# A change to a kernel

A Trainium2 kernel in raw Bass. Each change is traced through the code before it is run; then its result is given, and at the end why.

## The inputs

From the reference program:

~~~python
D_MODEL = 1024
BATCH = 1
SEQ = 1024
DEPTH = 2
N_MIXERS = 3
D_FF = 4 * D_MODEL
NORM_EPS = 1e-6
ROPE_THETA = 10000.0
OUT_SCALE = 0.5
RET_HEADS = 4
RET_DK = D_MODEL // RET_HEADS
RET_DV = 2 * RET_DK
RET_QK = RET_HEADS * RET_DK
RET_V = RET_HEADS * RET_DV
RET_CHUNK = 128
SWA_HEADS = 16
SWA_KV_HEADS = 4
SWA_HEAD_DIM = D_MODEL // SWA_HEADS
SWA_GROUP = SWA_HEADS // SWA_KV_HEADS
SWA_WINDOW = 128
GDN_QK_HEADS = 8
GDN_V_HEADS = 16
GDN_HEAD_DIM = 128
GDN_QK = GDN_QK_HEADS * GDN_HEAD_DIM
GDN_V = GDN_V_HEADS * GDN_HEAD_DIM
GDN_CONV_DIM = 2 * GDN_QK + GDN_V
GDN_CONV = 4
GDN_CHUNK = 64
N_RET = (DEPTH + N_MIXERS - 1) // N_MIXERS
N_SWA = (DEPTH + N_MIXERS - 2) // N_MIXERS
N_GDN = (DEPTH + N_MIXERS - 3) // N_MIXERS
kernel_name = "hybrid_retention_swa_gdn_trunk"
~~~

The reference program's inputs, by name, type and shape:

~~~text
x: float32 [1, 1024, 1024]
positions: int32 [1, 1024]
norm_mix: float32 [2, 1024]
norm_mlp: float32 [2, 1024]
w_up: float32 [2, 1024, 4096]
w_down: float32 [2, 4096, 1024]
ret_w_in: float32 [1, 1024, 6144]
ret_w_out: float32 [1, 2048, 1024]
swa_w_in: float32 [1, 1024, 1536]
swa_q_gain: float32 [1, 64]
swa_k_gain: float32 [1, 64]
swa_sinks: float32 [1, 16]
swa_w_out: float32 [1, 1024, 1024]
gdn_w_in: float32 [0, 1024, 6176]
gdn_conv_w: float32 [0, 4, 4096]
gdn_a_log: float32 [0, 16]
gdn_dt_bias: float32 [0, 16]
gdn_out_gain: float32 [0, 128]
gdn_w_out: float32 [0, 2048, 1024]
~~~

## The kernel

This version passes the check below. Parts that the changes do not touch are left out, as marked.

~~~python
import math
from contextlib import ExitStack
import concourse.bass as bass
from concourse import mybir
F32 = mybir.dt.float32
F32R = mybir.dt.float32r
I32 = mybir.dt.int32
ALU = mybir.AluOpType
ACT = mybir.ActivationFunctionType
AX = mybir.AxisListType
P = 128
D = 1024
S = 1024
KT = D // P
TT = S // P
# ... lines 16 to 25 left out
SW_HEADS = 16
SW_KV = 4
SW_DH = 64
SW_GQ = (SW_HEADS // SW_KV) * SW_DH
SW_COLS = SW_GQ + 2 * SW_DH
SW_NH = SW_GQ // SW_DH + 1
THETA = 10000.0
RET_GROUPS = HEADS * DV // 256
MLP_GROUPS = D_FF // 256
RET_PIECES = 12
SW_PIECES = 8
PC_OUT = RET_PIECES * HEADS
PC_M0 = PC_OUT + 4 * RET_GROUPS
PC_SW = PC_M0 + 4 * MLP_GROUPS
PC_M1 = PC_SW + SW_PIECES * SW_KV
DG_M0 = RET_GROUPS
DG_SW = DG_M0 + MLP_GROUPS
DG_M1 = DG_SW + SW_KV
RSQ = 9
# ... lines 45 to 50 left out
NU = TT + 3
ROUND = 12582912.0
def wait(eng, sem, value):
    if isinstance(value, int) and value <= 0:
        return
    eng.wait_ge(sem, value)
def trunk(nc, x_in, positions, norm_mix, norm_mlp, w_up, w_down, ret_in, ret_out, sw_in, q_gain,
          k_gain, sinks, sw_out, c_ident, c_causal, c_mask, c_head, c_freq, c_freq_row, out, y_dram):
    ctx = ExitStack()
    with ctx:
        def sb(name, shape, dt=F32, stack=ctx):
            return stack.enter_context(nc.sbuf_tensor(name, shape, dt))
        def sem(name):
            return ctx.enter_context(nc.semaphore(name))
# ... lines 65 to 69 left out
        gain_b = sb("gain_b", [P, D])
        raw = sb("raw", [P, RING, PIECE])
        xn = sb("xn", [P, 2, D])
# ... lines 73 to 109 left out
        yn, y, yT, rope_u = xn[:, 0, 0:DV], xn[:, 0, DV:D], xn[:, 1, 0:DV], xn[:, 1, DV:D]
# ... lines 111 to 114 left out
        with ExitStack() as later:
# ... lines 116 to 131 left out
            with ExitStack() as s:
                ws_hi = sb("ws_hi", [P, KT, SW_COLS], F32R, s)
                ws_lo = sb("ws_lo", [P, KT, SW_COLS], F32R, s)
                kr = sb("kr", [P, 3, SW_DH], F32, s)
# ... lines 136 to 139 left out
                vp_hi = sb("vp_hi", [P, 9 * SW_DH], F32R, s)
                vp_lo = sb("vp_lo", [P, 9 * SW_DH], F32R, s)
# ... lines 142 to 145 left out
                qkgain = sb("qkgain", [P, SW_NH, SW_DH], F32, s)
                sink_b = sb("sink_b", [P, SW_HEADS], F32, s)
                swmask = sb("swmask", [P, 4, P], F32, s)
# ... lines 149 to 151 left out
                hss = sb("hss", [P, SW_NH], F32, s)
                hvar = sb("hvar", [P, SW_NH], F32, s)
                hrs = sb("hrs", [P, SW_NH], F32, s)
                htmp = sb("htmp", [P, SW_NH], F32, s)
                smax = sb("smax", [P, 4], F32, s)
                nmax = sb("nmax", [P, 4], F32, s)
                sdif = sb("sdif", [P, 4], F32, s)
                ssum = sb("ssum", [P, 4], F32, s)
                esink = sb("esink", [P, 4], F32, s)
                den = sb("den", [P, 4], F32, s)
                rden = sb("rden", [P, 4], F32, s)
# ... lines 163 to 172 stand in the diff
        BD = (0, 1, 2, 3)
        BV, BG, BK, BSC, BO, BST, BY = 0, 1, 2, 3, 4, 5, 7
        SA, SB, SS, SP_, SO = 0, 1, 2, 4, 6
        BDS = (7, 1)
        raw_in = [sem(f"raw_in{i}") for i in range(RING)]
        const_in = sem("const_in")
        passed = {"SP": sem("sp_passed"), "DVE": sem("dve_passed")}
        gain_in = sem("gain_in")
# ... lines 181 to 187 left out
        n_gained = sem("n_gained")
        n0_gained = sem("n0_gained")
# ... lines 190 to 192 left out
        n_tr = sem("n_tr")
        n_hi = sem("n_hi")
        n_lo = sem("n_lo")
        tab = sem("tab")
        tab_act = sem("tab_act")
# ... lines 198 to 229 left out
        x_add = sem("x_add")
        up_mm = sem("up_mm")
        relu_s = sem("relu_s")
        sqr_s = sem("sqr_s")
        a_hi_s = sem("a_hi_s")
# ... lines 235 to 240 stand in the diff
        sw_vhi = sem("sw_vhi")
        sw_vlo = sem("sw_vlo")
        sw_var = sem("sw_var")
        sw_rsq = sem("sw_rsq")
        sw_norm = sem("sw_norm")
# ... lines 246 to 266 left out
        def apart(eng):
            eng.sem_inc(passed[eng.engine.name], 1)
        def arrived(eng, m0, i, per, j, dmas=1):
            eng.wait_ge(raw_in[j % RING], 16 * (m0 // RING + j // RING + 1) + 16 * (per // RING) * i)
# ... lines 271 to 287 left out
        def rsqrt(dve, count, base, a, r, t, meanwhile=()):
            todo = list(meanwhile)
            each = -(-len(todo) // (RSQ - 1)) if todo else 0
            def step(k, ins):
                ins.then_inc(count, 1)
                for work in todo[each * k:each * (k + 1)]:
                    work()
                dve.wait_ge(count, base + k + 1)
            step(0, dve.tensor_scalar(r.bitcast(I32), a.bitcast(I32), 1, None, ALU.logical_shift_right))
            step(1, dve.tensor_scalar(r.bitcast(I32), r.bitcast(I32), -1.0, float(0x5F3759DF), ALU.mult, ALU.add))
            step(2, dve.scalar_tensor_tensor(t, r, -0.5, r, ALU.mult, ALU.mult))
            step(3, dve.tensor_tensor(t, t, a, ALU.mult))
            step(4, dve.scalar_tensor_tensor(r, t, 1.5, r, ALU.add, ALU.mult))
            c = math.sqrt(3 / 8)
            step(5, dve.scalar_tensor_tensor(t, r, c, r, ALU.mult, ALU.mult))
            step(6, dve.tensor_tensor(t, t, a, ALU.mult))
            step(7, dve.scalar_tensor_tensor(t, t, -10 / 8 / c, t, ALU.add, ALU.mult))
            step(8, dve.scalar_tensor_tensor(r, t, 15 / 8, r, ALU.add, ALU.mult))
        def product(pe, bank, pairs, halfway=None):
# ... lines 307 to 314 left out
        def xslot(n, t):
            if n == 0:
                return (xn[:, 0, :], xn[:, 1, :], state[:].rearrange("p a b -> p (a b)"), cosr[:])[t % 4]
            if n < 3:
                return xn[:, t % 2, :]
            return (relu_t, sqr_t)[t % 2][:].rearrange("p a b -> p (a b)")
        def tr_bank(n, t, q):
            return ((6, 7), (2, 3))[t % 2][q] if n == 0 else BT[n][q]
        def norm_sq(act, n, t, x_ready):
            k = TT * n + t
            x_ready(t)
            wait(act, n_sq, k)
            to = ps[:, 4:6, :] if n < 3 else squares[:].rearrange("p (a b) -> p a b", b=HALF)
            act.activation(to, x[:, t, :].rearrange("p (a b) -> p a b", b=HALF), ACT.Square,
                           accum_out=ss[:, t:t + 1]).then_inc(n_sq, 1)
        def norm_hi(act, n, t):
            for q in range(2):
                act.wait_ge(n_tr, 2 * (TT * n + t) + q + 1)
                act.activation(hT_hi[:, 4 * q:4 * q + 4, t * P:(t + 1) * P],
                               ps[:, tr_bank(n, t, q), :].rearrange("p (k n) -> p k n", n=P), ACT.Copy).then_inc(n_hi, 1)
        def norm_scale(act, n, t):
            act.wait_ge(n_rsq, RSQ * ((TT * n + t) // 2 + 1))
            if n == 0:
                act.wait_ge(n0_gained, t // 2 + 1)
            else:
                act.wait_ge(n_gained, TT * (n - 1) + t + 1)
            act.activation(xslot(n, t), xslot(n, t), ACT.Copy,
                           scale=rstd[:, t:t + 1]).then_inc(n0_even if n == 0 else n_scaled, 1)
        def norm_act(act, n, u, x_ready):
            if u < TT:
                norm_sq(act, n, u, x_ready)
            if u >= 3:
                norm_hi(act, n, u - 3)
            if 1 <= u <= TT:
                norm_scale(act, n, u - 1)
# ... lines 350 to 355 left out
        def norm_lows(dve, n, t):
            return [lambda q=q: norm_dve_lo(dve, n, t, q) for q in range(2)]
        def norm_rstd(dve, n, t, lows=()):
            k = TT * n + t
            pair = slice(t - 1, t + 1)
            dve.wait_ge(n_sq, k + 1)
            dve.tensor_scalar(var[:, pair], ss[:, pair], 1.0 / D, EPS, ALU.mult, ALU.add).then_inc(n_var, 1)
            dve.wait_ge(n_var, k // 2 + 1)
            work = [lambda: None] * (RSQ - 1)
            work[2:2 + 2 * len(lows):2] = lows
            rsqrt(dve, n_rsq, RSQ * (k // 2), var[:, pair], rstd[:, pair], rtmp[:, pair], work)
        def norm_dve(dve, n, u, behind=()):
            lows = norm_lows(dve, n, u - 3) if u >= 3 else []
            if u < TT and u % 2:
                norm_rstd(dve, n, u, lows)
                lows = []
            for work in lows + list(behind):
                work()
        def norm_pool(pool, n, t, x_ready):
            if t == 0:
# ... lines 376 to 382 stand in the diff
            dve.wait_ge(n_rsq, RSQ * (t // 2 + 1))
            wait(dve, n_tr, 2 * (t - 3))
            dve.scalar_tensor_tensor(xslot(0, t), x[:, t, :], rstd[:, t:t + 1], gain_b[:], ALU.mult,
                                     ALU.mult).then_inc(n0_odd, 1)
        def norm_pe(pe, n, t):
# ... lines 388 to 394 left out
            for q in range(2):
                wait(pe, n_lo, 2 * (t - 2) + q + 1 if n == 0 else 2 * (k - 1) + q + 1)
                for j in range(4):
                    c = (4 * q + j) * P
                    last = pe.transpose(ps[:, tr_bank(n, t, q), j * P:(j + 1) * P], xslot(n, t)[:, c:c + P], ident[:])
                last.then_inc(n_tr, 1)
        def norm_behind(pe, n):
            def done(t):
# ... lines 403 to 408 stand in the diff
            eng.wait_ge(n_lo, 2 * (TT * n + t + 1))
        def load_x(sp, t):
            sp.dma_start(x[:, t, :], x_in[0, t * P:(t + 1) * P, :]).then_inc(x_in_s[t], 16)
        def load_gain(sp, n, row):
# ... lines 413 to 421 stand in the diff
            product(pe, ps[:, banks[(2 * t + c) % nb], :],
                    [(aT_hi[b][:, k, t * P:(t + 1) * P], aT_lo[b][:, k, t * P:(t + 1) * P],
                      wd_hi[b][:, k, c * HALF:(c + 1) * HALF], wd_lo[b][:, k, c * HALF:(c + 1) * HALF])
                     for k in range(2)]).then_inc(down_mm, 1)
        def down_tile(pe, g, t, b=0, banks=BD):
            for c in range(2):
                down_half(pe, g, t, c, b, banks)
        def add_half(dve, g, t, c, banks=BD):
            dve.wait_ge(down_mm, 16 * g + 2 * t + c + 1)
            xs = x[:, t, c * HALF:(c + 1) * HALF]
            dve.tensor_tensor(xs, ps[:, banks[(2 * t + c) % len(banks)], :], xs, ALU.add).then_inc(x_add, 1)
# ... lines 433 to 441 stand in the diff
        def x_final(eng, g):
            return lambda t: eng.wait_ge(x_add, 16 * g + 2 * t + 2)
        def mlp_up(pe, u, i, halfway=None):
            half, f = i // 2, i % 2
            wait(pe, relu_s, 4 * u + i - 1)
# ... lines 447 to 451 left out
        def mlp_pe(pe, g, u0, dg0, pc0, n, tile_done):
            pe.wait_ge(w_lo, pc0 + 4 * g + 2)
            for i in range(4):
                if isinstance(g, int) and g == 0:
# ... lines 456 to 500 left out
        def mlp_pool(pool, g, u0):
            for i in range(4):
# ... lines 503 to 505 left out
                pool.tensor_tensor(sqr_t[:, i % 2, :], relu_t[:, i % 2, :], relu_t[:, i % 2, :], ALU.mult).then_inc(sqr_s, 1)
# ... lines 507 to 533 left out
        def mlp_dve_all(dve, u0, dg0, pc0, last_adds):
            def adds(g):
                for t in range(TT):
                    add_tile(dve, dg0 + g, t)
                    if t == 1:
                        mlp_up_lo(dve, g + 1, pc0)
            mlp_dve(dve, 0, u0, dg0, pc0, lambda: adds(0))
            with dve.Fori(1, MLP_LAST) as g:
                mlp_dve(dve, g, u0, dg0, pc0, lambda: adds(g))
            mlp_dve(dve, MLP_LAST, u0, dg0, pc0, last_adds)
# ... lines 544 to 600 left out
        def chunk_pe(pe, h, n):
            k = NCH * h + n
            cols = slice(n * CH, (n + 1) * CH)
# ... lines 604 to 652 left out
        def chunk_used(eng, h, n):
            if n:
                eng.wait_ge(upd_mm, (NCH - 1) * h + n)
            else:
                wait(eng, o_mm, NCH * h)
# ... lines 658 to 678 left out
        def chunk_act(act, h, n, before_end):
            k = NCH * h + n
            cols = slice(n * CH, (n + 1) * CH)
# ... lines 682 to 720 left out
        def rope_dve(dve, h, i):
            half = i % 2
            cols = slice(half * HALF, (half + 1) * HALF)
# ... lines 724 to 726 left out
            dve.tensor_tensor(kq[:, j, cols], a, cosr[:, cols], ALU.mult).then_inc(rope_mul, 1)
            dve.tensor_tensor(kq[:, j + 1, cols], b, cosr[:, cols], ALU.mult).then_inc(rope_mul, 1)
            wait(dve, rope_add, 8 * h + 2 * i - 1)
            dve.tensor_tensor(rope_t[:], b, sinr[:, cols], ALU.mult).then_inc(rope_mul, 1)
            wait(dve, rope_add, 8 * h + 2 * i)
            dve.tensor_tensor(rope_u, a, sinr[:, cols], ALU.mult).then_inc(rope_mul, 1)
        def rope_pool(pool, h, i):
            cols = slice((i % 2) * HALF, (i % 2 + 1) * HALF)
# ... lines 735 to 739 left out
        def y_pool(pool, h, n):
# ... lines 741 to 744 left out
            pool.tensor_tensor(y, yn, sgate[:], ALU.mult).then_inc(y_s, 1)
        def v_lo_dve(dve, h, n):
            dve.wait_ge(v_hi_s, NCH * h + n + 1)
            dve.scalar_tensor_tensor(v_lo[:], ps[:, BV, :], hc[:, 0:1], v_hi[:].bitcast(F32),
                                     ALU.mult, ALU.subtract).then_inc(v_lo_s, 1)
# ... lines 750 to 752 left out
        def chunk_dve(dve, h, n, before_end):
            k = NCH * h + n
            cols = slice(n * CH, (n + 1) * CH)
# ... lines 756 to 760 left out
            dve.tensor_tensor(sc[:], ps[:, BSC, 0:CH], causal[:], ALU.mult).then_inc(sc_masked, 1)
# ... lines 762 to 774 left out
            dve.tensor_scalar(gvar[:], mv[:, 1:2], hc[:, 2:3], EPS, ALU.mult, ALU.add).then_inc(stats, 1)
            dve.wait_ge(stats, 3 * k + 3)
            more = n < NCH - 1
            def update():
# ... lines 779 to 782 left out
                else:
                    dve.scalar_tensor_tensor(state[:], state[:], hc[:, 3:4], upd, ALU.mult, ALU.add).then_inc(st_upd, 1)
# ... lines 785 to 787 left out
            dve.tensor_tensor(gscale[:], grs[:], hc[:, 1:2], ALU.mult).then_inc(g_scale, 1)
            dve.wait_ge(g_scale, 2 * k + 1)
            dve.scalar_tensor_tensor(gbias[:], mv[:, 0:1], -1.0, gscale[:], ALU.mult, ALU.mult).then_inc(g_scale, 1)
            if more:
# ... lines 792 to 795 left out
                dve.scalar_tensor_tensor(st_lo[:], state[:], hc[:, 3:4], st_hi[:].bitcast(F32),
                                         ALU.mult, ALU.subtract).then_inc(st_lo_s, 1)
        def head_dve(dve, h, last):
# ... lines 799 to 801 left out
            for i in range(4):
                rope_dve(dve, h, i)
                for j in range(2):
                    m = 4 + 2 * i + j
                    if isinstance(h, int) and h == 0 and m == 4:
                        dve.wait_ge(w_lo, 4)
                    hi, lo, jj = (wv_hi, wv_lo, m - 4) if m < 8 else (wqg_hi, wqg_lo, m - 8)
                    split_lo(dve, 0, h, RET_PIECES, m, lo[:, jj, :], hi[:, jj, :])
# ... lines 810 to 818 left out
        def qk_sp(sp, h, js=range(4)):
# ... lines 820 to 848 left out
        def out_act(act, g, b):
            if isinstance(g, int) and g == 0:
                act.wait_ge(g_mm, NCH * HEADS)
            elif isinstance(g, int) and g == 1:
# ... lines 853 to 877 left out
        KC = SW_HEADS * SW_DH
        VC = KC + SW_KV * SW_DH
        def sw_sp_in(sp, g):
            for j in range(2):
                load_piece(sp, PC_SW, g, SW_PIECES, j, sw_w[:, :, bass.ds(SW_GQ * g + j * P, P)], P)
            for j in range(2):
# ... lines 884 to 887 left out
                dst = raw[:, 2 + j, 0:KT * SW_DH].rearrange("p (k n) -> p k n", n=SW_DH)
                sp.dma_start(dst, sw_w[:, :, bass.ds(c + SW_DH * g, SW_DH)]).then_inc(raw_in[2 + j], 16)
# ... lines 890 to 897 left out
        def sw_piece(j):
# ... lines 899 to 901 left out
            if j < 4:
                c = SW_GQ + (j - 2) * SW_DH
                return (raw[:, j, 0:KT * SW_DH].rearrange("p (k n) -> p k n", n=SW_DH),
                        ws_hi[:, :, c:c + SW_DH], ws_lo[:, :, c:c + SW_DH])
# ... lines 906 to 911 left out
        def sw_split_lo(dve, g, j):
            dve.wait_ge(w_hi, PC_SW + SW_PIECES * g + j + 1)
            src, hi, lo = sw_piece(j)
            dve.tensor_tensor(lo, src, hi.bitcast(F32), ALU.subtract).then_inc(w_lo, 1)
        def a_pe(pe, g, t):
            i = TT * g + t
            if t == 0:
                pe.wait_ge(w_lo, PC_SW + SW_PIECES * g + 4)
                if isinstance(g, int) and g == 0:
                    pe.wait_ge(x_add, 16 * DG_SW)
# ... lines 922 to 927 stand in the diff
        def b_pe(pe, g, t):
            i = TT * g + t
            pe.wait_ge(sw_radd, i + 1)
            wait(pe, sw_qlo, 2 * i)
            wait(pe, x_add, 16 * DG_SW + 2 * (i - 2))
            krf = kr[:, :, :].rearrange("p a d -> p (a d)")
            for j in range(2):
                pe.transpose(ps[:, SB, j * P:(j + 1) * P], qr[:, j * P:(j + 1) * P], ident[:])
            pe.transpose(ps[:, SB, 2 * P:3 * P], krf[:, SW_DH:3 * SW_DH], ident[:])
            pe.transpose(ps[:, SB, 3 * P:4 * P], krf[:, 0:2 * SW_DH], ident[:]).then_inc(b_mm, 1)
# ... lines 938 to 953 left out
        def e_pe(pe, g, t):
# ... lines 955 to 957 left out
            if isinstance(g, int) and i == 0:
                hT_ready(pe, 2, TT - 1)
            pairs = []
            for s in range(2):
                vs = t % 4 if t % 2 == s else (t - 1) % 4
                for odd in range(2):
                    c = slice(2 * SW_DH * vs + SW_DH * (1 - odd), 2 * SW_DH * vs + SW_DH * (3 - odd))
                    pairs.append((vp_hi[:, c], vp_lo[:, c], pT_hi[:, s, odd::2, :], pT_lo[:, s, odd::2, :]))
            product(pe, ps[:, SO, 0:2 * P].rearrange("p (j n) -> p j n", n=P), pairs).then_inc(e_mm, 1)
        def f_pe(pe, g, t, c):
# ... lines 968 to 972 left out
            down_half(pe, DG_SW + g, t, c, 0, BDS)
        def v_cols(t):
            c = SW_DH * (2 * (t % 4) + 1)
            return slice(c, c + SW_DH)
        def sq_act(act, g, t):
            i = TT * g + t
# ... lines 979 to 988 stand in the diff
            wait(act, e_mm, i - 2)
            act.activation(vp_hi[:, v_cols(t)], ps[:, SA, SW_GQ + SW_DH:SW_COLS],
                           ACT.Copy).then_inc(sw_vhi, 1)
        def prob_act(act, g, t):
            i = TT * g + t
# ... lines 994 to 1019 left out
        def oT_act(act, g, t):
            i = TT * g + t
            act.wait_ge(e_mm, i + 1)
            wait(act, down_mm, 16 * (DG_SW + g - 1) + 2 * t + 2)
# ... lines 1024 to 1031 left out
                              ALU.subtract).then_inc(sw_qlo, 1)
        def pT_dve(dve, g, t, s):
            i = TT * g + t
            dve.wait_ge(sw_phi, 2 * i + s + 1)
            dve.tensor_tensor(pT_lo[:, s, :, :], ps[:, SP_ + s, :].rearrange("p (j n) -> p j n", n=P),
                              pT_hi[:, s, :, :].bitcast(F32), ALU.subtract).then_inc(sw_plo, 1)
# ... lines 1038 to 1043 stand in the diff
            dve.scalar_tensor_tensor(prob[:, 2 * j:2 * j + 2, :, :].rearrange("p h s n -> p h (s n)"),
                                     ps[:, SS + j, :].rearrange("p (h n) -> p h n", h=2),
                                     SW_DH ** -0.5, mask, ALU.mult, ALU.add).then_inc(sw_masked, 1)
        def max_dve(dve, g, t, j):
            i = TT * g + t
            dve.wait_ge(sw_masked, 2 * i + j + 1)
# ... lines 1050 to 1052 left out
        def sink_dve(dve, g, t, step):
            i = TT * g + t
            if step == 0:
                dve.wait_ge(sw_max, 5 * i + 2)
                dve.tensor_tensor(smax[:], smax[:], sink_b[:, bass.ds(4 * g, 4)], ALU.max).then_inc(sw_max, 1)
            else:
                dve.wait_ge(sw_max, 5 * i + 3)
                dve.tensor_scalar(nmax[:], smax[:], -1.0, None, ALU.mult).then_inc(sw_max, 1)
                dve.tensor_tensor(sdif[:], sink_b[:, bass.ds(4 * g, 4)], smax[:], ALU.subtract).then_inc(sw_max, 1)
        def den_dve(dve, g, t):
            i = TT * g + t
            dve.wait_ge(sw_exp, 5 * (i + 1))
            wait(dve, sw_prob, 2 * i)
# ... lines 1066 to 1076 stand in the diff
            dve.tensor_scalar(hvar[:], hss[:], 1.0 / SW_DH, EPS, ALU.mult, ALU.add).then_inc(sw_var, 1)
        def scale_dve(dve, g, t, meanwhile):
            i = TT * g + t
            dve.wait_ge(sw_var, 2 * i + 2)
            rsqrt(dve, sw_rsq, RSQ * i, hvar[:], hrs[:], htmp[:], meanwhile)
            dve.wait_ge(sw_gain, i + 1)
            dve.tensor_tensor(qkn, qk_raw[:],
# ... lines 1084 to 1089 stand in the diff
        def rope_sw_pool(pool, g, t):
            i = TT * g + t
            h = SW_DH // 2
            nq = SW_NH - 1
            pool.wait_ge(sw_raw, i + 1)
# ... lines 1095 to 1100 stand in the diff
            pool.tensor_tensor(q4, x4[:, 0:nq], coss[:, t, :].unsqueeze(1).unsqueeze(1).to_broadcast([P, nq, 2, h]),
                               ALU.mult)
            pool.tensor_tensor(k3, x4[:, nq], coss[:, t, :].unsqueeze(1).to_broadcast([P, 2, h]),
                               ALU.mult).then_inc(sw_rcos, 1)
            pool.wait_ge(sw_rcos, i + 1)
            pool.wait_ge(sw_rsin, i + 1)
            s4 = rope_s.rearrange("p a (e d) -> p a e d", e=2)
# ... lines 1108 to 1111 left out
        def prob_dve(dve, g, t):
# ... lines 1113 to 1115 left out
            dve.tensor_tensor(half, half, rden[:, 0:2].unsqueeze(2).to_broadcast([P, 2, 2 * P]),
                               ALU.mult).then_inc(sw_prob, 1)
# ... lines 1118 to 1132 left out
        def drain_act(act, s, at):
            ready = x_final(act, DG_M1 - 1)
            if (s, at) == (TT - 1, "pT"):
                act.wait_ge(a_mm, TT * SW_KV)
                for t in range(4):
                    norm_sq(act, 3, t, ready)
            if (s, at) == (TT, "pT"):
                norm_scale(act, 3, 0)
                norm_scale(act, 3, 1)
            if (s, at) == (TT, "oT"):
                norm_hi(act, 3, 0)
            if (s, at) == (TT + 1, "pT"):
                norm_hi(act, 3, 1)
                norm_scale(act, 3, 2)
                norm_sq(act, 3, 4, ready)
            if (s, at) == (TT + 1, "oT"):
                norm_hi(act, 3, 2)
                norm_scale(act, 3, 3)
                norm_sq(act, 3, 5, ready)
                act.wait_ge(e_mm, TT * SW_KV)
                mlp_up_hi(act, 0, PC_M1, (0,))
                norm_hi(act, 3, 3)
                mlp_up_hi(act, 0, PC_M1, (1,))
                norm_scale(act, 3, 4)
                norm_sq(act, 3, 6, ready)
                norm_sq(act, 3, 7, ready)
                norm_hi(act, 3, 4)
                norm_scale(act, 3, 5)
                norm_scale(act, 3, 6)
                norm_hi(act, 3, 5)
                norm_scale(act, 3, 7)
                norm_hi(act, 3, 6)
                norm_hi(act, 3, 7)
        def drain_dve(dve, s, at):
            def lows(*tiles):
                for t in tiles:
                    for low in norm_lows(dve, 3, t):
                        low()
            if (s, at) == (TT - 1, "end"):
                norm_rstd(dve, 3, 1)
            if (s, at) == (TT, "pT"):
                norm_rstd(dve, 3, 3)
            if (s, at) == (TT, "end"):
                lows(0)
            if (s, at) == (TT + 1, "down"):
                lows(1)
            if (s, at) == (TT + 1, "end"):
                lows(2)
                norm_rstd(dve, 3, 5)
                mlp_up_lo(dve, 0, PC_M1, (0,))
                lows(3)
                mlp_up_lo(dve, 0, PC_M1, (1,))
            if (s, at) == (TT + 2, "end"):
                norm_rstd(dve, 3, 7)
                lows(4, 5, 6, 7)
        def sw_steps(which, eng):
            def item(g, s, lag):
                if s - lag >= 0:
                    return (g, s - lag)
                if isinstance(g, int) and g == 0:
                    return None
                return (g - 1, s - lag + TT)
            def run(f, g, s, lag):
                it = item(g, s, lag)
                if it and (s - lag < TT):
# ... lines 1198 to 1207 stand in the diff
                        drain_pe(eng, s, "D")
                    run(lambda *a: f_pe(*a, 0), g, s, 3)
                    run(c_pe, g, s, 1)
                    run(lambda *a: f_pe(*a, 1), g, s, 3)
                    run(e_pe, g, s, 2)
# ... lines 1213 to 1221 stand in the diff
                        for j in range(4, 8):
                            sw_split_hi(eng, g, j)
                    if s == TT - 1 and not last_group:
                        eng.wait_ge(a_mm, TT * (g + 1))
                        for j in range(4):
                            sw_split_hi(eng, g + 1, j)
                    if last_group:
                        drain_act(eng, s, "pT")
                    run(exp_act, g, s, 1)
                    run(oT_act, g, s, 2)
                    if last_group:
                        drain_act(eng, s, "oT")
# ... lines 1234 to 1240 stand in the diff
                    masks = ([lambda j=j: mask_half(eng, *softmax, j) for j in range(2)] +
                             [lambda j=j: max_dve(eng, *softmax, j) for j in range(2)] +
                             [lambda j=j: sink_dve(eng, *softmax, j) for j in range(2)]
                             if softmax and s - 1 < TT else [])
                    if s == TT - 1 and not last_group:
                        splits = [lambda j=j: sw_split_lo(eng, g + 1, j) for j in range(4)]
                        work = lows + splits[:1] + masks[:4] + splits[1:3] + masks[4:] + splits[3:]
                    else:
                        work = lows + masks
# ... lines 1250 to 1256 stand in the diff
                    if s == 2:
                        for j in range(4, 8):
                            sw_split_lo(eng, g, j)
                    down = item(g, s, 3)
                    if down and s - 3 < TT:
                        add_tile(eng, DG_SW + down[0], down[1], BDS)
                    if last_group:
                        drain_dve(eng, s, "down")
                    run(oT_dve, g, s, 2)
                    run(den_dve, g, s, 1)
                    run(prob_dve, g, s, 1)
                    if last_group:
                        drain_dve(eng, s, "end")
                if which == "pool":
                    run(rope_sw_pool, g, s, 0)
                    if last_group and s == TT - 1:
                        for t in range(TT):
                            norm_pool(eng, 3, t, x_final(eng, DG_M1 - 1))
            def group(g, last_group):
                for s in range(TT):
                    step(g, s, last_group)
            group(0, False)
            with eng.Fori(1, SW_KV - 1) as g:
                group(g, False)
# ... lines 1281 to 1288 stand in the diff
                lambda: dve.tensor_scalar(work, work, ROUND, ROUND, ALU.add, ALU.subtract),
                lambda: dve.scalar_tensor_tensor(turn, work, -C1, angle, ALU.mult, ALU.add),
                lambda: dve.scalar_tensor_tensor(turn, work, -C2, turn, ALU.mult, ALU.add),
                lambda: dve.scalar_tensor_tensor(turn, work, -C3, turn, ALU.mult, ALU.add),
                lambda: dve.tensor_scalar(turn, turn, quarter * TWO_PI, PI_IN, ALU.add, ALU.min),
                lambda: dve.tensor_scalar(turn, turn, -PI_IN, None, ALU.max),
            )
            def one(n, step):
                dve.wait_ge(tab, base + n)
                step().then_inc(tab, 1)
            return [lambda n=n, step=step: one(n, step) for n, step in enumerate(steps)]
        @block.sync
        def _(sp):
# ... lines 1302 to 1304 left out
            sp.dma_start(pos_i, positions[0].partition_broadcast(P)).then_inc(pos_in, 16)
# ... lines 1306 to 1330 left out
            mlp_sp_all(sp, 0, PC_M0)
            load_gain(sp, 2, norm_mix[1])
            sw_sp_in(sp, 0)
            sp.wait_ge(a_lo_s, 4 * MLP_GROUPS)
            for a in range(SW_NH - 1):
                sp.dma_start(qkgain[:, a, :], q_gain[0].partition_broadcast(P)).then_inc(sw_const, 16)
            sp.dma_start(qkgain[:, SW_NH - 1, :], k_gain[0].partition_broadcast(P)).then_inc(sw_const, 16)
            sp.dma_start(sink_b[:], sinks[0].partition_broadcast(P)).then_inc(sw_const, 16)
# ... lines 1339 to 1345 stand in the diff
            sw_sp_out(sp, SW_KV - 1)
            load_gain(sp, 3, norm_mlp[1])
            mlp_sp_all(sp, 1, PC_M1)
            for t in range(TT):
                sp.wait_ge(x_add, 16 * (DG_M1 + MLP_LAST) + 2 * t + 2)
# ... lines 1351 to 1353 left out
        def _(act):
            ready = lambda t: act.wait_ge(x_in_s[t], 16)
            weights = lambda j: split_hi(act, 0, 0, RET_PIECES, j, wqg_hi[:, j, :])
            norm_sq(act, 0, 0, ready)
            norm_sq(act, 0, 1, ready)
            norm_sq(act, 0, 2, ready)
            norm_scale(act, 0, 0)
            norm_sq(act, 0, 3, ready)
            norm_hi(act, 0, 0)
            weights(0)
            norm_scale(act, 0, 2)
            norm_hi(act, 0, 1)
            weights(1)
            norm_hi(act, 0, 2)
            norm_hi(act, 0, 3)
            norm_sq(act, 0, 4, ready)
            norm_sq(act, 0, 5, ready)
            norm_sq(act, 0, 6, ready)
            norm_scale(act, 0, 4)
            norm_sq(act, 0, 7, ready)
            norm_hi(act, 0, 4)
            norm_scale(act, 0, 6)
            weights(2)
            norm_hi(act, 0, 5)
            weights(3)
            norm_hi(act, 0, 6)
            norm_hi(act, 0, 7)
            act.wait_ge(tab, 9)
            act.activation(sinr[:], turns, ACT.Sin).then_inc(tab_act, 1)
            act.wait_ge(tab, 16)
            act.activation(cosr[:], turns, ACT.Sin).then_inc(tab_act, 1)
# ... lines 1385 to 1389 left out
            out_act(act, 1, 1)
            with act.Fori(1, RET_GROUPS // 2) as gg:
                for b in range(2):
                    out_act(act, 2 * gg + b, b)
            mlp_up_hi(act, 0, PC_M0)
# ... lines 1395 to 1412 stand in the diff
        def _(dve):
            sine = table(dve, 2, ang, turns, posf, 0.0)
            lows = lambda *tiles: [low for t in tiles for low in norm_lows(dve, 0, t)]
            norm_rstd(dve, 0, 1)
            norm_odd_dve(dve, 1)
            norm_rstd(dve, 0, 3, lows(0))
            norm_odd_dve(dve, 3)
            for low in lows(1, 2, 3):
                low()
            dve.wait_ge(pos_in, 16)
            dve.wait_ge(const_in, 64)
            dve.tensor_copy(posf, pos_i).then_inc(tab, 1)
            dve.wait_ge(tab, 1)
            dve.tensor_scalar(ang, posf, freq[:], None, ALU.mult).then_inc(tab, 1)
            norm_rstd(dve, 0, 5)
            norm_odd_dve(dve, 5)
            for step in sine[:2]:
                step()
            norm_rstd(dve, 0, 7, lows(4))
            norm_odd_dve(dve, 7)
            for step in sine[2:3] + lows(5) + sine[3:4] + lows(6, 7) + sine[4:]:
                step()
            dve.wait_ge(tab_act, 1)
            for step in table(dve, 9, ang, turns, posf, 0.25):
                step()
            dve.wait_ge(tab_act, 2)
# ... lines 1439 to 1445 left out
                if 3 <= t < 7:
                    out_lo(dve, 1, 1, t - 3)
            with dve.Fori(0, RET_GROUPS // 2 - 1) as gg:
                out_dve(dve, 2 * gg + 1, 1)
                out_dve(dve, 2 * gg + 2, 0)
# ... lines 1451 to 1457 stand in the diff
                    dve.tensor_tensor((sins, coss)[step - 1][:], pos_sf[:].unsqueeze(2).to_broadcast([P, TT, 32]),
                                      freq_row[:].unsqueeze(1).to_broadcast([P, TT, 32]), ALU.mult).then_inc(tab, 1)
# ... lines 1460 to 1472 stand in the diff
        @block.gpsimd
        def _(pool):
            ready = lambda t: pool.wait_ge(x_in_s[t], 16)
            weights = lambda j: split_lo(pool, 0, 0, RET_PIECES, j, wqg_lo[:, j, :], wqg_hi[:, j, :])
            norm_pool(pool, 0, 0, ready)
            norm_pool(pool, 0, 2, ready)
            weights(0)
            weights(1)
            norm_pool(pool, 0, 4, ready)
            norm_pool(pool, 0, 6, ready)
# ... lines 1483 to 1487 left out
            for t in range(TT):
                norm_pool(pool, 1, t, x_final(pool, RET_GROUPS - 1))
            mlp_pool_all(pool, 0)
            pool.wait_ge(a_lo_s, 4 * MLP_GROUPS)
            for z in (kr, kT_hi, kT_lo, vp_hi, vp_lo):
                flat = z[:].rearrange({2: "p a -> p a", 3: "p a b -> p (a b)", 4: "p a b c -> p (a b c)"}[len(z.shape)])
                pool.memset(flat if z is kr else flat.bitcast(F32), 0.0).then_inc(sw_zero, 1)
            for t in range(TT):
                norm_pool(pool, 2, t, x_final(pool, DG_SW - 1))
# ... lines 1497 to 1499 left out
        def _(pe):
# ... lines 1501 to 1510 left out
            mlp_pe_all(pe, 0, DG_M0, PC_M0, 1, 2)
# ... lines 1512 to 1515 left out
def _constants():
# ... lines 1517 to 1530 left out
    return {"c_ident": np.eye(P, dtype=np.float32), "c_causal": causal, "c_mask": mask, "c_head": head,
            "c_freq": freq(DK).astype(np.float32).reshape(P, 1),
            "c_freq_row": np.ascontiguousarray(np.broadcast_to(freq(SW_DH).astype(np.float32), (P, 32)))}
# ... lines 1534 to 1549 left out
~~~

## The check

Each version is built for the chip and then run in the instruction-level simulator with its race detector on. The run must end, and the outputs must be finite and agree with the reference within bounds. A version can fail by a data race, a semaphore race, a deadlock, NaN or inf, wrong values, a read of memory that it has not written, or a refusal by the build. The simulator fills memory that was never written with NaN and refuses most reads of bytes that still belong to an earlier tile.

## Change 1, to the kernel above

~~~diff
--- before.py
+++ after.py
@@ -163,10 +163,11 @@
                 qk_raw = sb("qk_raw", [P, SW_NH, SW_DH], F32, s)
         prob = xn[:, 0, :].rearrange("p (h s n) -> p h s n", s=2, n=P)
         nqk = SW_NH * SW_DH
-        qkn = xn[:, 1, 0:nqk].rearrange("p (a d) -> p a d", d=SW_DH)
-        rope_s = xn[:, 1, nqk:2 * nqk].rearrange("p (a d) -> p a d", d=SW_DH)
-        qr = xn[:, 1, 2 * nqk:2 * nqk + SW_GQ]
-        work_s = qk_raw[:, 0:4, :].rearrange("p a d -> p (a d)").rearrange("p (t f) -> p t f", f=32)
+        qkn = gain_b[:, 0:nqk].rearrange("p (a d) -> p a d", d=SW_DH)
+        rope_s = gain_b[:, nqk:2 * nqk].rearrange("p (a d) -> p a d", d=SW_DH)
+        qr = gain_b[:, 2 * nqk:2 * nqk + SW_GQ]
+        gains = (gain_b[:], gain_b[:], gain_b[:], xn[:, 1, :])
+        work_s = swmask[:, 0:2, :].rearrange("p b n -> p (b n)").rearrange("p (t f) -> p t f", f=32)
         ps = ctx.enter_context(nc.psum_tensor("ps", [P, 8, HALF], F32))
         BT = ((6, 7), (6, 7), (6, 7), (2, 3))
         BU = (4, 5)
@@ -235,6 +236,7 @@
         a_lo_s = sem("a_lo_s")
         sw_const = sem("sw_const")
         sw_zero = sem("sw_zero")
+        sw_mask = sem("sw_mask")
         a_mm = sem("a_mm")
         sw_sq = sem("sw_sq")
         sw_raw = sem("sw_raw")
@@ -376,7 +378,7 @@
                 pool.wait_ge(gain_in, 16 * (n + 1))
             x_ready(t)
             wait(pool, n_tr, 2 * (t - 3) if n == 0 else 2 * (TT * n + t - 1))
-            pool.tensor_tensor(xslot(n, t), x[:, t, :], gain_b[:], ALU.mult).then_inc(n0_gained if n == 0 else n_gained, 1)
+            pool.tensor_tensor(xslot(n, t), x[:, t, :], gains[n], ALU.mult).then_inc(n0_gained if n == 0 else n_gained, 1)
         def norm_odd_dve(dve, t):
             if t == 1:
                 dve.wait_ge(gain_in, 16)
@@ -403,6 +405,8 @@
                 if t >= 3:
                     norm_pe(pe, n, t - 3)
                 if t == TT - 1:
+                    if n == 2:
+                        a_pe(pe, 0, 0)
                     norm_pe(pe, n, TT - 3)
             return done
         def hT_ready(eng, n, t):
@@ -413,9 +417,11 @@
             if n == 1:
                 sp.wait_ge(n0_gained, TT // 2)
                 sp.wait_ge(n0_odd, TT // 2)
-            elif n:
-                sp.wait_ge(n_gained, TT * (n - 1))
-            sp.dma_start(gain_b[:], row.partition_broadcast(P)).then_inc(gain_in, 16)
+            elif n == 2:
+                sp.wait_ge(n_gained, TT)
+            elif n == 3:
+                sp.wait_ge(n_tr, 2 * TT * 3)
+            sp.dma_start(gains[n], row.partition_broadcast(P)).then_inc(gain_in, 16)
         def down_half(pe, g, t, c, b=0, banks=BD):
             nb = len(banks)
             wait(pe, x_add, 16 * g + 2 * t + c + 1 - nb)
@@ -433,9 +439,9 @@
         def add_tile(dve, g, t, banks=BD):
             for c in range(2):
                 add_half(dve, g, t, c, banks)
-        def last_group_dve(dve, g, n, lo):
+        def last_group_dve(dve, g, n, lo, units=NU):
             add_tile(dve, g, 0)
-            for u in range(NU):
+            for u in range(units):
                 more = [lambda c=c: add_half(dve, g, u + 1, c) for c in range(2)] if u + 1 < TT else []
                 norm_dve(dve, n, u, more)
                 lo(u)
@@ -922,6 +928,7 @@
             if isinstance(g, int) and g == 0:
                 hT_ready(pe, 2, min(t, TT - 1))
             wait(pe, sw_vlo, i)
+            wait(pe, sw_sq, i)
             product(pe, ps[:, SA, 0:SW_COLS],
                     [(hT_hi[:, k, t * P:(t + 1) * P], hT_lo[:, k, t * P:(t + 1) * P], ws_hi[:, k, :], ws_lo[:, k, :])
                      for k in range(KT)]).then_inc(a_mm, 1)
@@ -979,10 +986,13 @@
             act.wait_ge(a_mm, i + 1)
             wait(act, sw_rcos, i)
             wait(act, sw_rsin, i)
+            if isinstance(g, int) and i == 0:
+                act.wait_ge(n_gained, TT * 2)
             act.activation(qkn, ps[:, SA, 0:SW_NH * SW_DH].rearrange("p (a d) -> p a d", d=SW_DH),
                            ACT.Square).then_inc(sw_sq, 1)
         def copy_act(act, g, t):
             i = TT * g + t
+            act.wait_ge(a_mm, i + 1)
             wait(act, sw_norm, i)
             act.activation(qk_raw[:], ps[:, SA, 0:SW_NH * SW_DH].rearrange("p (a d) -> p a d", d=SW_DH),
                            ACT.Copy).then_inc(sw_raw, 1)
@@ -1038,6 +1048,8 @@
         def mask_half(dve, g, t, j):
             i = TT * g + t
             b = 2 if t == 0 else (1 if t % 2 else 0)
+            if isinstance(g, int) and i == 0 and j == 0:
+                dve.wait_ge(sw_mask, 16)
             dve.wait_ge(c_mm, 2 * i + j + 1)
             wait(dve, d_mm, 2 * i)
             mask = swmask[:, b:b + 2, :].rearrange("p s n -> p (s n)").unsqueeze(1).to_broadcast([P, 2, 2 * P])
@@ -1066,11 +1078,13 @@
             dve.tensor_tensor(den[:], ssum[:], esink[:], ALU.add).then_inc(sw_den, 1)
             dve.wait_ge(sw_den, 2 * i + 1)
             dve.reciprocal(rden[:], den[:]).then_inc(sw_den, 1)
-        def var_dve(dve, g, t):
+        def vlo_dve(dve, g, t):
             i = TT * g + t
             dve.wait_ge(sw_vhi, i + 1)
             dve.tensor_tensor(vp_lo[:, v_cols(t)], ps[:, SA, SW_GQ + SW_DH:SW_COLS],
                               vp_hi[:, v_cols(t)].bitcast(F32), ALU.subtract).then_inc(sw_vlo, 1)
+        def var_dve(dve, g, t):
+            i = TT * g + t
             dve.wait_ge(sw_sq, i + 1)
             dve.tensor_reduce(hss[:], qkn, axis=AX.X, op=ALU.add).then_inc(sw_var, 1)
             dve.wait_ge(sw_var, 2 * i + 1)
@@ -1084,6 +1098,8 @@
                               hrs[:].unsqueeze(2).to_broadcast([P, SW_NH, SW_DH]), ALU.mult).then_inc(sw_norm, 1)
             dve.wait_ge(sw_norm, i + 1)
             wait(dve, sw_radd, i)
+            if isinstance(g, int) and i == 0:
+                dve.wait_ge(tab_act, 3)
             dve.tensor_tensor(rope_s.rearrange("p a (e d) -> p a e d", e=2), qkn.rearrange("p a (e d) -> p a e d", e=2),
                               sins[:, t, :].unsqueeze(1).unsqueeze(1).to_broadcast([P, SW_NH, 2, SW_DH // 2]),
                               ALU.mult).then_inc(sw_rsin, 1)
@@ -1095,6 +1111,8 @@
             pool.tensor_tensor(qk_raw[:], qk_raw[:], qkgain[:], ALU.mult).then_inc(sw_gain, 1)
             pool.wait_ge(sw_norm, i + 1)
             wait(pool, b_mm, i)
+            if isinstance(g, int) and i == 0:
+                pool.wait_ge(tab_act, 4)
             x4 = qkn.rearrange("p a (e d) -> p a e d", e=2)
             q4 = qr.rearrange("p (a e d) -> p a e d", e=2, d=h)
             k3 = kr[:, 1, :].rearrange("p (e d) -> p e d", e=2)
@@ -1198,10 +1216,13 @@
                     f(eng, *it)
             def step(g, s, last_group):
                 if which == "pe":
-                    if isinstance(g, int) and g == 0 and s == 1:
+                    begins = isinstance(g, int) and g == 0
+                    if begins and s == 1:
                         norm_pe(eng, 2, TT - 2)
+                    if not (begins and s == 0):
+                        run(a_pe, g, s, 0)
+                    if begins and s == 1:
                         norm_pe(eng, 2, TT - 1)
-                    run(a_pe, g, s, 0)
                     run(b_pe, g, s, 1)
                     run(d_pe, g, s, 2)
                     if last_group:
@@ -1213,9 +1234,12 @@
                     if last_group:
                         drain_pe(eng, s, "end")
                 if which == "act":
-                    run(sq_act, g, s, 0)
+                    ahead = isinstance(g, int) and g == 0 and s == 0
+                    if not ahead:
+                        run(sq_act, g, s, 0)
                     run(qkT_act, g, s, 1)
-                    run(copy_act, g, s, 0)
+                    if not ahead:
+                        run(copy_act, g, s, 0)
                     run(pT_act, g, s, 2)
                     if s == 2:
                         eng.wait_ge(down_mm, 16 * (DG_SW + g))
@@ -1234,7 +1258,10 @@
                     run(prob_act, g, s, 1)
                 if which == "dve":
                     run(qkT_dve, g, s, 1)
-                    run(var_dve, g, s, 0)
+                    ahead = isinstance(g, int) and g == 0 and s == 0
+                    if not ahead:
+                        run(vlo_dve, g, s, 0)
+                        run(var_dve, g, s, 0)
                     behind = item(g, s, 2)
                     lows = [lambda j=j: pT_dve(eng, *behind, j) for j in range(2)] if behind and s - 2 < TT else []
                     softmax = item(g, s, 1)
@@ -1250,7 +1277,8 @@
                         if last_group and s == TT:
                             work = lows + [lambda: drain_dve(eng, s, "pT")] + masks
                     if s < TT:
-                        scale_dve(eng, g, s, work)
+                        if not ahead:
+                            scale_dve(eng, g, s, work)
                     else:
                         for w in work:
                             w()
@@ -1281,8 +1309,8 @@
             group(SW_KV - 1, True)
             for s in range(TT, TT + 3):
                 step(SW_KV - 1, s, True)
-        SW_FIRST_SPLITS = {2: (0, 1), 4: (2, 3)}
-        SW_TABLES = {4: (0, 3), 6: (3, 8), 7: (8, 11), 8: (11, 17)}
+        SW_FIRST_HI = {3: (0, 1), 5: (2, 3)}
+        SW_FIRST_LO = {3: (0,), 4: (1,), 5: (2, 3)}
         def table(dve, base, angle, turn, work, quarter):
             steps = (
                 lambda: dve.tensor_scalar(work, angle, 1.0 / TWO_PI, quarter, ALU.mult, ALU.add),
@@ -1339,7 +1367,8 @@
             sp.dma_start(pos_si[:], positions[0].rearrange("(t p) -> p t", p=P),
                          allow_slow_non_contiguous=True).then_inc(sw_const, 16)
             sp.dma_start(freq_row[:], c_freq_row).then_inc(sw_const, 16)
-            sp.dma_start(swmask[:], c_mask).then_inc(sw_const, 16)
+            sp.wait_ge(tab, 33)
+            sp.dma_start(swmask[:], c_mask).then_inc(sw_mask, 16)
             with sp.Fori(0, SW_KV - 1) as g:
                 sw_sp_out(sp, g)
                 sw_sp_in(sp, g + 1)
@@ -1395,18 +1424,31 @@
             for u in range(NU):
                 norm_act(act, 1, u, x_final(act, RET_GROUPS - 1))
             mlp_act_all(act, 0, DG_M0, PC_M0)
-            for u in range(NU):
-                norm_act(act, 2, u, x_final(act, DG_SW - 1))
-                if u == 2:
+            ready = x_final(act, DG_SW - 1)
+            for u in range(TT - 1):
+                if u == 3:
                     act.wait_ge(a_lo_s, 4 * MLP_GROUPS)
-                for j in SW_FIRST_SPLITS.get(u, ()):
+                norm_sq(act, 2, u, ready)
+                if u >= 3:
+                    norm_hi(act, 2, u - 3)
+                for j in SW_FIRST_HI.get(u, ()):
                     sw_split_hi(act, 0, j)
+                if u:
+                    norm_scale(act, 2, u - 1)
+            norm_sq(act, 2, TT - 1, ready)
+            norm_hi(act, 2, 4)
+            norm_scale(act, 2, 6)
+            act.wait_ge(sw_zero, 5)
+            copy_act(act, 0, 0)
+            norm_hi(act, 2, 5)
+            norm_scale(act, 2, 7)
+            sq_act(act, 0, 0)
+            norm_hi(act, 2, 6)
             act.wait_ge(tab, 26)
             act.activation(sins[:], sins[:], ACT.Sin).then_inc(tab_act, 1)
             act.wait_ge(tab, 33)
             act.activation(coss[:], coss[:], ACT.Sin).then_inc(tab_act, 1)
-            act.wait_ge(tab_act, 4)
-            act.wait_ge(sw_zero, 5)
+            norm_hi(act, 2, 7)
             sw_steps("act", act)
             mlp_act_all(act, MLP_GROUPS, DG_M1, PC_M1)
         @block.vector
@@ -1451,7 +1493,7 @@
             last_group_dve(dve, RET_GROUPS - 1, 1, lambda u: mlp_up_lo(dve, 0, PC_M0) if u == 1 else None)
             def angles(step):
                 if step == 0:
-                    dve.wait_ge(sw_const, 16 * (SW_NH + 4))
+                    dve.wait_ge(sw_const, 16 * (SW_NH + 3))
                     dve.tensor_copy(pos_sf[:], pos_si[:]).then_inc(tab, 1)
                 else:
                     dve.wait_ge(tab, 17)
@@ -1460,13 +1502,28 @@
             table_steps = ([lambda i=i: angles(i) for i in range(3)] + table(dve, 19, sins[:], sins[:], work_s, 0.0) +
                            table(dve, 26, coss[:], coss[:], work_s, 0.25))
             def attention_ahead(u):
-                for j in SW_FIRST_SPLITS.get(u, ()):
+                for j in SW_FIRST_LO.get(u, ()):
                     sw_split_lo(dve, 0, j)
-                for step in table_steps[slice(*SW_TABLES.get(u, (0, 0)))]:
+                if u in (4, 6):
+                    tables(3)
+            def tables(count):
+                for step in table_steps[:count]:
                     step()
-            mlp_dve_all(dve, 0, DG_M0, PC_M0, lambda: last_group_dve(dve, DG_SW - 1, 2, attention_ahead))
-            dve.wait_ge(tab_act, 4)
-            dve.wait_ge(sw_zero, 5)
+                del table_steps[:count]
+            def last_adds():
+                last_group_dve(dve, DG_SW - 1, 2, attention_ahead, TT - 1)
+                lows = lambda *tiles: [low for t in tiles for low in norm_lows(dve, 2, t)]
+                norm_rstd(dve, 2, 7, lows(4))
+                tables(3)
+                vlo_dve(dve, 0, 0)
+                for low in lows(5):
+                    low()
+                tables(4)
+                var_dve(dve, 0, 0)
+                scale_dve(dve, 0, 0, table_steps + lows(6))
+                for low in lows(7):
+                    low()
+            mlp_dve_all(dve, 0, DG_M0, PC_M0, last_adds)
             sw_steps("dve", dve)
             mlp_dve_all(dve, MLP_GROUPS, DG_M1, PC_M1,
                         lambda: [add_tile(dve, DG_M1 + MLP_LAST, t) for t in range(TT)])
~~~

### Trace

1. Hunks, in order.
 - `qkn`, `rope_s`, `qr` move from `xn[:, 1]` to `gain_b`; `gains[3]` is `xn[:, 1, :]`; `work_s` moves from `qk_raw` to `swmask`.
 - New semaphore `sw_mask`.
 - `norm_pool` reads `gains[n]`.
 - `norm_behind` issues `a_pe(0, 0)` before `norm_pe(2, 5)`.
 - `load_gain` has new waits and destination.
 - `last_group_dve` gains `units`.
 - `a_pe` waits `sw_sq`; `sq_act` waits `n_gained`; `copy_act` waits `a_mm`; `mask_half` waits `sw_mask`.
 - `var_dve` is split into `vlo_dve` and `var_dve`.
 - DVE waits `tab_act` 3 before `sins`; Pool waits 4 before `coss`.
 - `sw_steps` skips the (0, 0) work that now runs ahead.
 - SP waits `tab` 33 before the mask DMA.
 - The ACT and DVE preludes are rewritten, and the `sw_const` wait falls by 16.

2. Sizes. SW_GQ = 256, SW_NH = 5, nqk = 320. `qkn` is 0:320, `rope_s` 320:640, `qr` 640:896, inside 1024. `work_s` is 2*128 = 256 elements = 8 by 32, as before. No tensor grows.

3. Is `gain_b` free before Square writes it? Pool increments `n_gained` 8 times for n=1 and 8 for n=2. `act.wait_ge(n_gained, TT * 2)` waits for 16, the last read of the n=2 gain. `rope_s` and `qr` are written after `sw_norm`, which follows `sw_sq`. In later steps `sq_act` still waits `sw_rcos` and `sw_rsin`. Ordered.

4. Is `xn[:, 1]` free for gain 3? `sp.wait_ge(n_tr, 48)`: 16 transpose groups' increments per norm, three norms, so tile 7 of norm 2 is transposed. Norm 3 uses `relu_t`/`sqr_t` as slots, and `prob` is exactly `xn[:, 0]`. Pool waits `gain_in` 64 before reading `gains[3]`. No printed line uses `xn[:, 1]` in attention.

5. `sw_const` arithmetic. Five gains, sink, positions and frequency row make 8 DMAs = 128, and DVE waits 16*(5+3) = 128, all of them. Does Pool's read of `qkgain` still follow the DMAs, now that ACT's `tab_act` 4 wait is gone? DVE passes the 128 wait at u=4. ACT's `norm_scale(2, 6)` waits `n_rsq` 9*12 = 108, made by `norm_rstd(2, 7)`, later on DVE. `copy_act(0, 0)` comes after that, and Pool waits `sw_raw` 1. The chain holds.

6. Table steps: 3 + 7 + 7 = 17. Taken: 3 at u=4, 3 at u=6, 3 after rstd 7, 4 after `lows(5)`, leaving 4. `tab` starts at 16 and reads 19, 22, 25, 29, 33. Sine ends at 26, cosine at 33, matching the ACT waits. Each step that `table` makes waits `tab` at base+n, so the shared `work_s` is ordered on DVE. `scale_dve` gets 4 + 2 = 6 items; each = ceil(6/8) = 1, so all run.

7. `swmask`. First scratch write is at u=6, after DVE waited for `down_mm` of the last MLP group, hence after every a_lo. The mask DMA follows `tab` 33. `mask_half(0, 0, 0)` waits `sw_mask` 16. The scratch is written before it is read.

8. Deadlock walk, norm 2.
 - ACT u=3: sq 3, hi 0 (PE `norm_pe` 0 at done(3)), weight splits 0 and 1, scale 2. DVE u=3: rstd 3 with lows 0, adds of tile 4, split lo 0.
 - u=5: ACT sq 5, hi 2, splits 2 and 3, scale 4. DVE rstd 5 with lows 2, adds 6, split lo 2 and 3.
 - u=6: ACT sq 6, hi 3, scale 5. DVE lows 3, adds 7.
 - PE at done(7): `norm_pe` 4, then `a_pe(0, 0)`, which needs `w_lo` PC_SW+4, `x_add` 16*DG_SW and `n_lo` 34. DVE delivers all three by u=6.
 - ACT then: sq 7, hi 4, scale 6 (DVE rstd 7 needs sq 7 and hi 4, both earlier). `copy_act` needs `a_mm` 1 and `sw_zero` 5; Pool memsets before norm 2.

9. Continue.
 - DVE `vlo_dve` gets `sw_vhi` 1 from `copy_act`; lows 5 needs hi 5, next on ACT; PE `norm_pe` 5 needs lows 4, inside rstd 7.
 - `sq_act` needs `n_gained` 16: Pool tile 7 needs `n_tr` 44, tile 5's transpose. Available.
 - PE then has `norm_pe` 6 (lows 5), `a_pe(0, 1)` (`sw_vlo` 1, `sw_sq` 1), `norm_pe` 7 (lows 6).
 - ACT hi 6, `tab` 26 (DVE reached 29), sines, `tab` 33 from `scale_dve`'s meanwhile work, cosines, hi 7.
 - DVE `scale_dve` needs `sw_gain` 1 from Pool and `tab_act` 3, then lows 7. SP blocked at `tab` 33 holds up the mask and later pieces, not pieces 0 to 3. Pieces 4 to 7 are wanted at s=2. No cycle.

10. Zeroed tiles. DVE dropped its `sw_zero` wait. `vlo_dve` waits `sw_vhi`, whose write follows ACT's `sw_zero` 5. The kT tiles are reached through `b_mm`, later still. Covered.

11. PSUM bank 0. `a_pe(0, 0)` follows `x_add` for the whole group, so the down readers are finished. `a_pe(0, 1)` waits both `sw_vlo` 1 and `sw_sq` 1; `sw_sq` matters because Square now comes after Copy at (0, 0). Writes are ordered against every reader.

12. Can ACT and DVE read bank 0 together? At (0, 0) `vlo_dve` waits only `sw_vhi` 1 and reads columns 320:384. `sq_act` reads 0:320 and waits on `a_mm`, `n_gained` and, through `norm_scale`, `n_rsq`. None of them implies `sw_vlo`. These two reads are unordered. Before, Square preceded Copy, so DVE's read followed both. The Trainium skill's PSUM page says two engines in one bank and quadrant collide on silicon, reads included. No bytes are written, so values in an ordinary memory model do not depend on it. Between them ACT has hi 5 and scale 7, while DVE's subtraction covers only 64 columns, after at most three small table steps. An actual overlap is therefore unlikely, but no semaphore forbids it. Whether the checker flags read against read is not shown.

13. Remaining places. `copy_act`'s new `a_mm` wait covers its running before Square. In later steps Square still precedes Copy. `last_group_dve` with units 7 still adds tile 7 at u=6, and lows 4 to 7 each run once. `n_hi` and `n_lo` stay in tile order. Operands keep their engines, and Pool touches no PSUM.

14. Weighing. Counts, scratch reuse and the cross-engine walk close. The open point is step 12, a pair of unordered reads with no writer, and a byte-conflict detector would accept it. The riskiest new write is Square into `gain_b`, closed by `act.wait_ge(n_gained, TT * 2)`. The forecast is a pass, with a PSUM bank conflict as the alternative.

Verdict before the run: it passes the check (chance of passing: 69 in 100).

### Result

The version failed with a data race.

~~~text
PsumBankConflict: PSUM bank conflict (core 0): Activation READ(ps) and the earlier DVE READ(ps) both use PSUM bank 0, partitions 0-31, and nothing orders them: the earlier instruction is DVE instruction #1516 and engine Activation is only synchronized with DVE instructions through #1512.
Prior Instruction I-5602 : DVE TensorTensor wait:S[sw_vhi]>=1 out=[dt.float32r@vp_lo_set+64:[[576, 128], [1, 64]]] in=[dt.float32@ps_set+320:[[4096, 128], [1, 64]], dt.float32@vp_hi_set+64:[[576, 128], [1, 64]]] op=AluOpType.subtract  update:S[sw_vlo]++1
Current Instruction I-1885 : ACT Activation wait:S[n_gained]>=16 out=[dt.float32@gain_b_set:[[1024, 128], [1, 320]]] in=[dt.float32@ps_set:[[4096, 128], [1, 320]], 0, 1, 0] func=ActivationFunctionType.Square  update:S[sw_sq]++1
~~~

## Trying a fix

Step 12 found this fault: `vlo_dve(0, 0)` is DVE's earlier read at `ps_set+320`, and `sq_act(0, 0)` is the Activation read waiting `n_gained` 16. Their bank 0 accesses need an edge; ACT waiting for `sw_vlo` 1 supplies it and keeps Copy before Square.

~~~diff
--- before.py
+++ after.py
@@ -989,4 +989,5 @@
             if isinstance(g, int) and i == 0:
                 act.wait_ge(n_gained, TT * 2)
+                act.wait_ge(sw_vlo, 1)
             act.activation(qkn, ps[:, SA, 0:SW_NH * SW_DH].rearrange("p (a d) -> p a d", d=SW_DH),
                            ACT.Square).then_inc(sw_sq, 1)
~~~

`sw_vlo` reaches 1 when DVE's subtraction is complete, so Square can no longer meet it in bank 0. DVE needs `sw_vhi` 1 from the earlier `copy_act`, tile 7's square and `norm_hi(2, 4)`, all ahead of Square on ACT, so no cycle arises. Later steps have Square before Copy and `a_pe` waiting for the previous `sw_vlo`. The remaining risk is a second fault hidden in the moved `gain_b`, mask or table work. Chance of passing: 84 in 100.

The patched version passed the check.

The pass confirms that the added edge removes the conflict and closes no wait cycle; the patched version was not run on a chip. It is a cure. It gives up any overlap of the first Square with DVE's subtraction, and `norm_hi(act, 2, 6)` now queues behind that wait. The rest of change 1 stands. The wait `wait(pe, sw_sq, i)` is still needed for `a_pe(0, 1)`, because Square comes after Copy at (0, 0).

## Why change 1 failed

The rule that decides the case is on the Trainium skill's PSUM page: accesses by two engines to one bank and quadrant must be kept apart, reads against reads included. By that page an overlap on a chip raises PSUM_COLLISION, status 1004, and can return wrong data. Whether these two short reads would overlap was not run. Before the change, Square ran ahead of Copy on ACT, so the increment that released DVE's subtraction also implied that Square had finished.

The trace in hindsight. Step 12 found the exact pair, said that "no semaphore forbids it", and recalled that such reads collide on silicon. It then left the point open: "Whether the checker flags read against read is not shown". Step 14 went further and supposed that "a byte-conflict detector would accept it". Nothing printed supports a detector that looks at bytes alone, and the page that step 12 cites includes reads against reads. "An actual overlap is therefore unlikely" argued from timing, where the test is whether anything orders the accesses.

Step 11 closed bank 0 with "Writes are ordered against every reader", which holds but does not cover the two readers against each other.

The printed order showed the fault: `copy_act(act, 0, 0)`, `norm_hi(act, 2, 5)`, `norm_scale(act, 2, 7)`, `sq_act(act, 0, 0)`. The deciding counts in steps 5, 6, 8 and 9 recount correctly, and the patched version's pass agrees with them.

To carry over. When a change swaps two reads of one PSUM bank on an engine, recheck every other engine's read of that bank that was released by the later one: disjoint columns and the lack of a writer do not make unordered reads of one bank and quadrant by two engines safe.
